# A change to a kernel

A Trainium2 kernel in raw Bass. Each change is traced through the code before it is run; then its result is given, and at the end why.

## The inputs

From the reference program:

~~~python
D_MODEL = 1024
BATCH = 1
SEQ = 256
DEPTH = 1
MEM_LEN = 256
DIFF_HEADS = 4
DIFF_HEAD_DIM = 64
DIFF_WIDTH = DIFF_HEADS * 2 * DIFF_HEAD_DIM
MOBA_HEADS = 8
MOBA_HEAD_DIM = 64
MOBA_WIDTH = MOBA_HEADS * MOBA_HEAD_DIM
MIX_WIDTH = DIFF_WIDTH + MOBA_WIDTH
MOBA_BLOCK = 256
MOBA_TOPK = 3
Q_BLOCK = 128
ROPE_THETA = 500000.0
ROT_DIM = 64 // 4
MEM_HEADS = 4
MEM_HEAD_DIM = D_MODEL // MEM_HEADS
N_EXPERTS = 32
TOP_K = 4
D_FF = D_MODEL
SWIGLU_ALPHA = 1.702
SWIGLU_LIMIT = 7.0
LN_EPS = 1e-5
RMS_EPS = 1e-5
DEEPNORM_ALPHA = (2.0 * DEPTH) ** 0.25
DEEPNORM_BETA = (8.0 * DEPTH) ** -0.25
kernel_name = "hybrid_diffattn_moba_memxattn_moe_deepnorm"
~~~

The reference program's inputs, by name, type and shape:

~~~text
x: float32 [1, 256, 1024]
mem: float32 [1, 256, 1024]
w_in: float32 [1, 1024, 3072]
diff_lambda_q1: float32 [1, 64]
diff_lambda_k1: float32 [1, 64]
diff_lambda_q2: float32 [1, 64]
diff_lambda_k2: float32 [1, 64]
diff_subln_g: float32 [1, 128]
w_mix_out: float32 [1, 1024, 1024]
ln1_g: float32 [1, 1024]
ln1_b: float32 [1, 1024]
mem_ln_g: float32 [1024]
mem_ln_b: float32 [1024]
w_mem_q: float32 [1, 1024, 1024]
w_mem_kv: float32 [1, 1024, 2048]
w_mem_o: float32 [1, 1024, 1024]
ln2_g: float32 [1, 1024]
ln2_b: float32 [1, 1024]
w_router: float32 [1, 1024, 32]
b_router: float32 [1, 32]
w_mlp1: float32 [1, 32, 1024, 2048]
b_mlp1: float32 [1, 32, 2048]
w_mlp2: float32 [1, 32, 1024, 1024]
b_mlp2: float32 [1, 32, 1024]
ln3_g: float32 [1, 1024]
ln3_b: float32 [1, 1024]
~~~

## The kernel

This version passes the check below. Parts that the changes do not touch are left out, as marked.

~~~python
from contextlib import ExitStack
import math
import numpy as np
import concourse.bass as bass
from concourse import mybir
F32 = mybir.dt.float32
F32R = mybir.dt.float32r
BF16 = mybir.dt.bfloat16
I32 = mybir.dt.int32
ALU = mybir.AluOpType
ACT = mybir.ActivationFunctionType
AX = mybir.AxisListType
ds = bass.ds
P = 128
D = 1024
S = 256
NT = S // P
KC = D // P
HD = 64
# ... lines 20 to 24 left out
MEM_SCALE = (D // MEM_HEADS) ** -0.5
ROT = 8
E = 32
TOPK = 4
SLOTS = 64
# ... lines 30 to 39 left out
PLACE = [0, 2, 4, 6, 8, 12, 10, 14, 18, 16, 20, 22]
# ... lines 41 to 46 left out
C_ID, C_IOTA, C_HOT, C_MASK, C_COS, C_SIN, C_TRI = 0, 128, 192, 225, 609, 625, 641
# ... lines 48 to 50 left out
def shape_constants():
# ... lines 52 to 61 left out
    ang = np.arange(S, dtype=np.float32)[:, None] * inv[None, :]
# ... lines 63 to 66 left out
def plan_banks():
# ... lines 68 to 72 left out
    jobs += [("S", m) for m in range(8)]
# ... lines 74 to 77 left out
    jobs += [("S", m) for m in range(8, 16)]
# ... lines 79 to 105 left out
def decoder_layer(nc, a):
# ... lines 107 to 109 left out
    with ExitStack() as ctx:
        def sb(name, shape, dt=F32):
            return ctx.enter_context(nc.sbuf_tensor(name, shape, dt))
        def sem(name):
            return ctx.enter_context(nc.semaphore(name))
        banks = [ctx.enter_context(nc.psum_tensor(f"bank{i}", [P, 512], F32)) for i in range(8)]
# ... lines 116 to 118 left out
        kmT = live[:, 0:KC * S].rearrange("p (c n) -> p c n", c=KC)
        qmT = live[:, KC * S:2 * KC * S].rearrange("p (c n) -> p c n", c=KC)
# ... lines 121 to 133 left out
        back = live[:, 3584:3840].rearrange("p (t n) -> p t n", t=NT)
        pick_w = live[:, 3840:4096].rearrange("p (t n) -> p t n", t=NT)
        pick_first = live[:, 3840:3968].rearrange("p (t n) -> p t n", t=NT)
        y_e, glu, sig, lin = (live[:, 4096 + 512 * i:4608 + 512 * i] for i in range(4))
        hidT = lin
        bias_parts = sb("bias_parts", [96, 2 * FF], BF16)
        pick = sb("pick", [P, NT, SLOTS], BF16)
        ident_b = sb("ident_b", [P, P], BF16)
        hot = sb("hot", [96, SLOTS], BF16)
        const = sb("const", [P, C_KEPT])
        pos = sb("pos", [P, NT, E + 1])
        wt = sb("wt", [P, NT, E + 1])
        stats = sb("stats", [P, 2, 2, 6])
        mv_ln = sb("mv_ln", [P, 8, 2])
        ln_s = sb("ln_s", [P, 8, 2])
        half = sb("half", [P, 8])
        small = sb("small", [P, 16])
        sweeps_i = sb("sweeps_i", [P, 1], I32)
        lam = sb("lam", [P, 8])
        top_max = sb("top_max", [P, 4, 2, GROUP])
        sums = sb("sums", [P, 4, 2, GROUP])
        recips = sb("recips", [P, 4, 2, GROUP])
        rms = sb("rms", [P, 3, 8])
        mem_s = sb("mem_s", [P, 4, MEM_HEADS, 2])
        ident = const[:, C_ID:C_ID + P]
        iota = const[:, C_IOTA:C_IOTA + SLOTS]
        ring = sb("ring", [P, 2 * NSLOT, 2048])
        ring_at = nc.sbuf_base - (2 * NSLOT) * 8192
        def at_place(name, shape, dt, place, skip=0):
            return nc.alloc_sbuf_tensor_at(name, shape, dt, offset=ring_at + 8192 * place + skip)
        qk_raw = at_place("qk_raw", [P, NT, 2, 512], F32, 3)
        qT = at_place("qT", [P, 4, S], F32, 4)
        kT = at_place("kT", [P, 4, S], F32, 4, 4096)
        v = at_place("v", [P, NT, D], F32, 6)
        aT = at_place("aT", [P, GROUP, SEG], F32, 7)
        left_m = at_place("left_m", [P, 2, KC, S], F32R, 8)
        mem_o = at_place("mem_o", [P, NT, D], F32, 10)
        bias_f = at_place("bias_f", [96, 2 * FF], F32, 10)
        vm = at_place("vm", [P, NT, D], F32, 11)
        left = at_place("left", [P, 2, KC, S], F32R, 12)
        left_o = left
        w_raw = at_place("w_raw", [P, RAW, 2, 512], F32, 14)
        w_low = at_place("w_low", [P, RAW, 2, 512], F32R, 14)
        w_high = at_place("w_high", [P, SPLIT, 2, 512], F32R, 18)
        gb = at_place("gb", [P, 2, D], F32, 21)
        h = at_place("h", [P, NT, D], F32, 22)
        last_gb = at_place("last_gb", [P, 2, D], F32, PLACE[0])
        result = at_place("result", [P, NT, D], F32, PLACE[0] + 1)
        filled_to = {}
        def in_place(name, shape, dt, place):
            size = math.prod(shape[1:]) * (2 if dt == BF16 else 4)
            at = filled_to.get(place, 0)
            filled_to[place] = at + size
            assert at + size <= 8192
            return at_place(name, shape, dt, place, at)
        trig = in_place("trig", [P, C_TRIG_END - C_KEPT], F32, 5)
        sub_g = in_place("sub_g", [P, P], F32, 5)
        lam_in = in_place("lam_in", [P, 4, HD], F32, 5)
        rope_tmp = in_place("rope_tmp", [P, 4, NT, 8, ROT], F32, 5)
        square = in_place("square", [P, P], F32, 5)
        router_in_rows = in_place("router_in_rows", [P, KC, E], F32, 5)
        router_b = in_place("router_b", [P, KC, E], F32, 5)
        cols2 = in_place("cols2", [P, 2, KC], F32, 5)
        router_sums = in_place("router_sums", [P, 2, E], F32, 5)
        ranks_early = in_place("ranks_early", [P, 2, P], BF16, 23)
# ... lines 199 to 206 stand in the diff
        x_in = [sem(f"x_in{i}") for i in range(2 * NT)]
        mem_in = [sem(f"mem_in{t}") for t in range(NT)]
        ident_in, const_in, tri_in = sem("ident_in"), sem("const_in"), sem("tri_in")
        gb_in, last_gb_in = sem("gb_in"), sem("last_gb_in")
        small_in, bias_in, router_in, b2_in = sem("small_in"), sem("bias_in"), sem("router_in"), sem("b2_in")
        unit_in = [sem(f"unit_in{i}") for i in range(RAW)]
        high_ready, low_ready = sem("high_ready"), sem("low_ready")
        unit_used = sem("unit_used")
        left_high = sem("left_high")
        bias_split = sem("bias_split")
        sums_ready, folded_ready = sem("sums_ready"), sem("folded_ready")
        first_ready, first_half, x_half_ready = sem("first_ready"), sem("first_half"), sem("x_half_ready")
        wt_ready, wt_turned, wtT_ready = sem("wt_ready"), sem("wt_turned"), sem("wtT_ready")
        bias_added = sem("bias_added")
        bias_cast, bias_rest = sem("bias_cast"), sem("bias_rest")
        pool_step, dve_step = sem("pool_step"), sem("dve_step")
        var_ready, rstd_ready, ln_ready = sem("var_ready"), sem("rstd_ready"), sem("ln_ready")
        lam_sums, lam_exp = sem("lam_sums"), sem("lam_exp")
        roped, max_ready, exp_ready, mixed = sem("roped"), sem("max_ready"), sem("exp_ready"), sem("mixed")
        squared, rms_var, rms_rstd = sem("squared"), sem("rms_var"), sem("rms_rstd")
        o_ready = sem("o_ready")
        mem_max, pm_ready = sem("mem_max"), sem("pm_ready")
        best_ready, route_exp, mask_ready = sem("best_ready"), sem("route_exp"), sem("mask_ready")
        part_ready = [sem(f"part_ready{t}") for t in range(NT)]
        rest_ready = [sem(f"rest_ready{t}") for t in range(NT)]
        sweeps_ready = sem("sweeps_ready")
        piece_in = [sem(f"piece_in{i}") for i in range(NSLOT)]
        pieces_used = sem("pieces_used")
        hot_ready, hot_used = sem("hot_ready"), sem("hot_used")
        pick_ready, pick_w_ready = sem("pick_ready"), sem("pick_w_ready")
        gathered, x_e_ready = sem("gathered"), sem("x_e_ready")
        up_done, up_read = sem("up_done"), sem("up_read")
        glu_ready, sig_ready, act_ready, hid_ready = sem("glu_ready"), sem("sig_ready"), sem("act_ready"), sem("hid_ready")
        turned, back_ready, scattered = sem("turned"), sem("back_ready"), sem("scattered")
        hid_turned, hidT_ready = sem("hid_turned"), sem("hidT_ready")
        down_done, y_ready = sem("down_done"), sem("y_ready")
        pos_moved, all_added = sem("pos_moved"), sem("all_added")
        out_written = sem("out_written")
        h1_moved, tables_moved = sem("h1_moved"), sem("tables_moved")
        def bank_for(pe, *name):
            b, n = plan[name]
            if n:
                pe.wait_ge(drained[b], n)
            return banks[b]
# ... lines 251 to 254 left out
        def wait_filled(eng, *name):
            b, n = plan[name]
            eng.wait_ge(filled[b], n + 1)
            return banks[b]
# ... lines 259 to 276 left out
        def slot(k):
            return ring[:, PLACE[k]:PLACE[k] + 2, :].rearrange("p a n -> p (a n)")
# ... lines 279 to 282 left out
        def _(sp):
# ... lines 284 to 288 left out
            def row(ap):
                return ap.broadcast_to([P, ap.shape[1]])
# ... lines 291 to 317 left out
            def free_slot(at):
                if at == 1:
                    wait_filled(sp, "Tmk", 1)
                elif at == 2:
                    wait_filled(sp, "S", 15)
                    wait_drained(sp, "S", 15)
# ... lines 324 to 342 left out
                elif at == 10:
                    wait_unit_used(sp, 63)
                    sp.wait_ge(ln_ready, 12)
                elif at == 11:
                    sp.wait_ge(h1_moved, NT)
                    sp.wait_ge(tables_moved, 2)
            def load(e, k, at):
                sp.dma_start(slot(at), expert_src(e, k)).then_inc(piece_in[at], 16)
            def wait_piece_used(before, k):
                if k == UP_PIECES - 1:
                    sp.wait_ge(up_done, before + 1)
                elif k == PIECES - 1:
                    sp.wait_ge(down_done, before + 1)
                else:
                    sp.wait_ge(pieces_used, before * (PIECES - 2) + (k + 1 if k < UP_PIECES else k))
            def prefetch(slots):
                for at in slots:
                    free_slot(at)
                    load(at // PIECES, at % PIECES, at)
            for u in range(RAW, UNITS * len(BLOCKS)):
                wait_unit_used(sp, u - RAW)
                load_unit(u)
                if u == 33:
                    sp.wait_ge(ln_ready, 4)
                    load_gains(a["ln1_g"], a["ln1_b"])
                if u == 42:
                    wait_filled(sp, "oT", 1, 1)
                    for i in range(3):
                        sp.dma_start(bias_f[E * i:E * (i + 1), :], a["b_mlp1"][0]).then_inc(bias_in, 16)
                if u == 56:
                    sp.wait_ge(ln_ready, 8)
                    load_gains(a["ln2_g"], a["ln2_b"])
                prefetch(EARLY[u] if u in EARLY else [])
            prefetch([6, 11, 7, 8, 5, 9, 10])
            def load_expert(e, before, parity, pieces=range(PIECES)):
                for k in pieces:
                    wait_piece_used(before, k)
                    load(e, k, PIECES * parity + k)
            load_expert(2, 0, 0)
            load_expert(3, 1, 1)
            with sp.Fori(1, E // 2 - 2) as i:
                for parity in range(2):
# ... lines 385 to 391 stand in the diff
            with sp.If(sweeps > 1):
                sp.wait_ge(bias_added, 1)
                with sp.Fori(0, sp.snap(sweeps - 1)) as s:
                    with sp.Fori(0, E // 2) as i:
                        for parity in range(2):
                            load_expert(sp.snap(2 * i + parity), sp.snap(s * E + 2 * i + (E - 2 + parity)), parity)
            sp.wait_ge(up_done, sp.snap(sweeps * E))
            for i, name in enumerate(("ln3_g", "ln3_b")):
                sp.dma_start(last_gb[:, i, :], row(a[name])).then_inc(last_gb_in, 16)
            for t in range(NT):
                for q in range(2):
                    sp.wait_ge(ln_ready, 12 + 2 * t + q + 1)
                    sp.dma_start(a["out"][0, P * t:P * (t + 1), 512 * q:512 * (q + 1)],
                                 result[:, t, 512 * q:512 * (q + 1)]).then_inc(out_written, 16)
            sp.wait_ge(out_written, 16 * 2 * NT)
        @block.gpsimd
        def _(pool):
            steps = [0]
            def step(ins):
                steps[0] += 1
                ins.then_inc(pool_step, 1)
                pool.wait_ge(pool_step, steps[0])
            step(pool.memset(half[:, :], -0.5))
            def inverse_root(n):
                pool.wait_ge(var_ready, n + 1)
                pool.tensor_tensor(ln_s[:, n, 1:2], ln_s[:, n, 0:1], half[:, 0:1], ALU.pow).then_inc(rstd_ready, 1)
            for n in range(2):
                inverse_root(n)
            pool.wait_ge(rms_var, 1)
            pool.tensor_tensor(rms[:, 2, :], rms[:, 1, :], half[:, :], ALU.pow).then_inc(rms_rstd, 1)
            for n in range(2, 8):
                inverse_root(n)
        @block.tensor
        def _(pe):
            def turn_rows(name, src, t, q):
                b = bank_for(pe, name, t, q)
                for j in range(4):
                    c = 4 * q + j
                    last = pe.transpose(b[:, P * j:P * (j + 1)], src[:, t, P * c:P * (c + 1)], ident)
                last.then_inc(filled_by(name, t, q), 1)
            def turned_rows(name):
                def before(c):
# ... lines 434 to 443 left out
            def project_rows(blk, act_, names, before=None, by_tile=False, between=None):
                b = [bank_for(pe, *names[t]) for t in range(NT)]
                for tiles in ([[0], [1]] if by_tile else [[0, 1]]):
                    for c in range(KC):
# ... lines 448 to 455 left out
                        for t in tiles:
                            mm = three_passes(b[t][:, :], [act_[:, part, c, P * t:P * (t + 1)] for part in range(2)],
                                              weights(u, c, slice(0, 512)), c == 0, c == KC - 1)
                            if c == KC - 1:
                                mm.then_inc(filled_by(*names[t]), 1)
                        if c % 2 and c < KC - 1 and tiles[-1] == NT - 1:
                            mm.then_inc(unit_used, 1)
            def project_cols(blk, act_, name, cb, before=None):
                b = [bank_for(pe, name, cb, j) for j in range(4)]
                for c in range(KC):
# ... lines 466 to 470 left out
                    for j in range(4):
                        mm = three_passes(b[j][:, 0:S], weights(u, c, slice(P * j, P * (j + 1))),
                                          [act_[:, part, c, :] for part in range(2)], c == 0, c == KC - 1)
                        if c == KC - 1:
                            mm.then_inc(filled_by(name, cb, j), 1)
                    if c % 2 and c < KC - 1:
                        mm.then_inc(unit_used, 1)
            def turn_heads(kind, index):
                pe.wait_ge(roped, index + 1)
                for t in range(NT):
                    b = bank_for(pe, "T" + kind, t)
                    for j in range(4):
                        last = pe.transpose(b[:, P * j:P * (j + 1)], qk_raw[:, t, index % 2, P * j:P * (j + 1)], ident)
                    last.then_inc(filled_by("T" + kind, t), 1)
            def score_pair(m):
                b = [bank_for(pe, "S", m + i) for i in range(2)]
                rows = [slice(HD * i, HD * (i + 1)) for i in range(2)]
                j = m % 8 // 2
                for i in range(2):
                    pe.matmul(b[i][:, P:SEG], qT[rows[i], j, P:S], kT[rows[i], j, :], start=True, stop=True)
                for i in range(2):
                    pe.matmul(b[i][:, 0:P], qT[rows[i], j, 0:P], kT[rows[i], j, 0:P], start=True, stop=True)\
                        .then_inc(filled_by("S", m + i), 1)
            def probs_at(j):
                return (j // 2, 2 * (j % 2)) if j < 4 else (2 + (j - 4) // 4, (j - 4) % 4)
            def turn_probs(j):
# ... lines 497 to 502 left out
                for n in range(3):
                    last = pe.transpose(b[:, P * n:P * (n + 1)], scores[:, g % 2, i, P * n:P * (n + 1)], ident)
# ... lines 505 to 583 left out
            def turn_mem_probs(hd):
                pe.wait_ge(pm_ready, hd + 1)
                b = bank_for(pe, "TP", hd)
                for mt in range(2):
                    for t in range(NT):
                        n = 2 * mt + t
                        last = pe.transpose(b[:, P * n:P * (n + 1)], pm[:, hd, t, P * mt:P * (mt + 1)], ident)
                last.then_inc(filled_by("TP", hd), 1)
            def weigh_mem(hd):
                wait_drained(pe, "TP", hd)
                b = bank_for(pe, "PM", hd)
                for i in range(2):
                    c = 2 * hd + i
                    for mt in range(2):
                        mm = pe.matmul(b[:, S * i:S * (i + 1)], vm[:, mt, P * c:P * (c + 1)], pm[:, hd, mt, :],
                                       start=(mt == 0), stop=(mt == 1))
                mm.then_inc(filled_by("PM", hd), 1)
            for cb in range(2):
# ... lines 602 to 608 left out
                for hd in (2 * cb, 2 * cb + 1):
                    b = bank_for(pe, "MS", hd)
                    for t in range(NT):
                        for i in range(2):
                            mm = pe.matmul(b[:, S * t:S * (t + 1)], qmT[:, 2 * hd + i, P * t:P * (t + 1)],
                                           kmT[:, 2 * hd + i, :], start=(i == 0), stop=(i == 1))
                    mm.then_inc(filled_by("MS", hd), 1)
# ... lines 616 to 638 left out
            def logits(t, chunks):
                b = bank_for(pe, "lg", t)
                for c in chunks:
                    if c % 4 == 0:
                        wait_drained(pe, "rT", t, c // 4)
                    mm = pe.matmul(b[:, 0:E], rT[:, c, P * t:P * (t + 1)], router_g[:, c, :],
                                   start=(c == 0), stop=(c == KC - 1))
                if chunks[-1] == KC - 1:
                    mm.then_inc(filled_by("lg", t), 1)
            def gather_first(t, q):
                for c in range(4 * q, 4 * q + 4):
                    at = 2 * P * (c // 2) + c % 2
                    mm = pe.matmul(banks[3 + 4 * q][:, SLOTS * c:SLOTS * (c + 1)], h2[:, t, at:at + 2 * P - 1:2],
                                   pick_first[:, t, :], start=(t == 0 and c % 4 == 0), stop=(t == 1 and c % 4 == 3))
                return mm
# ... lines 654 to 662 left out
            pe.wait_ge(first_ready, 1)
            pe.wait_ge(ln_ready, 10)
            gather_first(0, 0)
            b = bank_for(pe, "rank", 1)
            pe.wait_ge(mask_ready, 3)
            pe.matmul(b[:, 0:E], ones_b[:, :], mask_b[:, 0, :], start=True, stop=False)
            pe.matmul(b[:, 0:E], tri_b[:, :], mask_b[:, 1, :], start=False, stop=True)
            pe.matmul(b[:, E:2 * E], ones_b[:, :], mask_b[:, 0, :], start=True, stop=False)
            pe.matmul(b[:, E:2 * E], ones_b[:, :], mask_b[:, 1, :], start=False, stop=True)\
                .then_inc(filled_by("rank", 1), 1)
            bank_for(pe, "Y", 1, 1)
            gather_first(0, 1)
            pe.wait_ge(first_ready, 2)
            pe.wait_ge(ln_ready, 11)
            gather_first(1, 0).then_inc(first_half, 1)
            pe.wait_ge(ln_ready, 12)
            gather_first(1, 1).then_inc(gathered, 1)
            up, ty, xg = banks[0:2], banks[2], banks[3]
            acc = [[banks[4 + 2 * t + g] for g in range(2)] for t in range(NT)]
            for i in range(3):
                pe.wait_ge(drained[i], bank_jobs[i])
            def gather():
                for c in range(KC):
                    for n in range(6):
                        t, part = n // 3, n % 3
                        at = 2 * P * (c // 2) + c % 2
                        mm = pe.matmul(xg[:, SLOTS * c:SLOTS * (c + 1)], h_parts[:, t, part, at:at + 2 * P - 1:2],
                                       pick[:, t, :], start=(n == 0), stop=(n == 5))
                mm.then_inc(gathered, 1)
            def scatter(last, first=False):
                for t in range(NT):
                    for g in range(2):
                        rows = slice(64 * g, 64 * g + SLOTS)
                        mm = pe.matmul(acc[t][g][:, :], back[rows, t, :], y_e[rows, :], start=first, stop=last)
                        if last:
                            mm.then_inc(all_added, 1)
                if not last:
                    mm.then_inc(scattered, 1)
            def add_tokens(part):
                for t in range(NT):
                    for g in range(2):
                        pe.matmul(acc[t][g][:, :], ident_b[:, :], h_parts[:, t, part, 512 * g:512 * (g + 1)],
# ... lines 705 to 719 stand in the diff
                    pe.wait_ge(y_ready, before)
                for t in range(NT):
                    mm = pe.transpose(ty[:, P * t:P * (t + 1)], pick_w[:, t, :], ident)
                mm.then_inc(turned, 1)
                if before is not None:
                    pe.wait_ge(back_ready, before)
                    if second:
                        for t in range(NT):
                            for g in range(2):
                                bank_for(pe, "Y", t, g)
                    scatter(False, second)
            def gather_next(now):
                pe.wait_ge(pick_ready, now)
                gather()
            def serve(now, before, piece, first=False, second=False, tokens=False, ending=False):
                pe.wait_ge(hot_ready, now)
                pe.wait_ge(up_read, now)
                for n in range(2):
                    for g in range(2):
                        col = 1024 * g + 512 * n
                        mm = pe.matmul(up[n][64 * g:64 * g + SLOTS, :], hot[:, :], bias_parts[:, col:col + 512],
                                       start=True, stop=False)
                        if first and n == 0 and g == 0:
                            mm.then_inc(scattered, 1)
                mm.then_inc(hot_used, 1)
                pe.wait_ge(x_half_ready if first else x_e_ready, now)
                for k in range(KC):
                    if k % 2 == 0:
                        at = piece(k // 2)
                    if first and k == 4:
                        pe.wait_ge(x_e_ready, 1)
                    for n in range(2):
                        for g in range(2):
                            col = 2048 * (k % 2) + 1024 * g + 512 * n
                            mm = pe.matmul(up[n][64 * g:64 * g + SLOTS, :], x_e[:, k, :],
                                           slot(at)[:, col:col + 512], start=False, stop=(k == KC - 1))
                    if k % 2:
# ... lines 757 to 782 stand in the diff
                    for c in range(4):
                        for g in range(2):
                            mm = pe.matmul(ty[64 * g:64 * g + SLOTS, :],
                                           hidT[:, P * c + 64 * u:P * c + 64 * u + SLOTS],
                                           slot(at)[:, D * c + 512 * g:D * c + 512 * (g + 1)],
                                           start=(u == 0 and c == 0), stop=(u == 1 and c == 3))
                    mm.then_inc(pieces_used if u == 0 else down_done, 1)
            def piece_of(parity, loads):
                def piece(k):
                    pe.wait_ge(piece_in[PIECES * parity + k], loads)
                    return PIECES * parity + k
                return piece
            serve(1, None, piece_of(0, 16), first=True)
            serve(2, 1, piece_of(1, 16), second=True)
            with pe.Fori(1, E // 2 - 1) as i:
                for parity in range(2):
# ... lines 799 to 818 stand in the diff
                if i == 0:
                    act.wait_ge(bias_in, 16 * 3)
                else:
                    act.wait_ge(bias_rest, i)
                rows = slice(0, 96 - E * i)
                act.activation(bias_parts[rows, :], bias_f[rows, :], ACT.Copy)\
                    .then_inc(bias_cast if i < 2 else bias_split, 1)
            def copy_rows(name, dst, tiles):
                for t, q in tiles:
                    b = wait_filled(act, name, t, q)
                    act.activation(dst[:, 4 * q:4 * q + 4, P * t:P * (t + 1)],
                                   b[:, :].rearrange("p (c n) -> p c n", c=4), ACT.Copy).then_inc(drained_by(name, t, q), 1)
            units = [0]
            def split(count):
                for _ in range(count):
                    u = units[0]
                    units[0] += 1
                    act.wait_ge(unit_in[u % RAW], 16 * (u // RAW + 1))
                    if u >= SPLIT:
                        wait_unit_used(act, u - SPLIT)
                    act.activation(w_high[:, (u + 2) % SPLIT], w_raw[:, u % RAW], ACT.Copy).then_inc(high_ready, 1)
            def split_rows(name, dst, tiles):
                for t, q in tiles:
                    b = wait_filled(act, name, t, q)
                    act.activation(dst[:, 0, 4 * q:4 * q + 4, P * t:P * (t + 1)],
                                   b[:, :].rearrange("p (c n) -> p c n", c=4), ACT.Copy).then_inc(left_high, 1)
            def copy_to(dst, *name):
                b = wait_filled(act, *name)
                act.activation(dst, b[:, 0:512], ACT.Copy).then_inc(drained_by(*name), 1)
            def copy_heads(kind):
                for t in range(NT):
                    b = wait_filled(act, "T" + kind, t)
                    src = b[:, :].rearrange("p (j n) -> p j n", j=4)
                    to = qT if kind[1] == "q" else kT
                    act.activation(to[:, :, P * t:P * (t + 1)], src, ACT.Copy).then_inc(drained_by("T" + kind, t), 1)
            def exps(g):
                act.wait_ge(max_ready, g + 1)
                for t in range(NT):
                    for i in range(GROUP):
                        at = scores[:, g % 2, i, 0:P] if t == 0 else scores[:, g % 2, i, P:SEG]
                        last = act.activation(at, at, ACT.Exp, bias=top_max[:, g, t, i:i + 1], scale=SCALE,
                                              accum_out=sums[:, g, t, i:i + 1])
                last.then_inc(exp_ready, 1)
            def copy_probs(j):
# ... lines 863 to 865 left out
                act.activation(aT[:, j % GROUP, :], b[:, 0:SEG], ACT.Copy).then_inc(drained_by("TA", j), 1)
# ... lines 867 to 869 left out
            def copy_cols(name, cb, dst):
                for j in range(4):
                    b = wait_filled(act, name, cb, j)
                    act.activation(dst[:, 4 * cb + j, :], b[:, 0:S], ACT.Copy).then_inc(drained_by(name, cb, j), 1)
            def split_pair(hd):
                b = wait_filled(act, "PM", hd)
                act.activation(left_o[:, 0, 2 * hd:2 * hd + 2, :], b[:, :].rearrange("p (c n) -> p c n", c=2), ACT.Copy)\
# ... lines 877 to 916 left out
            def mem_exps(hd):
                b = wait_filled(act, "MS", hd)
                act.wait_ge(mem_max, hd + 1)
                for t in range(NT):
                    last = act.activation(pm[:, hd, t, :], b[:, S * t:S * (t + 1)], ACT.Exp,
# ... lines 922 to 953 left out
            copy_mem_probs(0)
            copy_mem_probs(1)
            mem_exps(2)
            mem_exps(3)
            split_pair(0)
            copy_mem_probs(2)
            split_pair(1)
            copy_mem_probs(3)
            split_pair(2)
            split_pair(3)
            split(4)
            assert units[0] == UNITS * len(BLOCKS)
            for t in range(NT):
                act.activation(h2[:, t, :], h[:, t, :], ACT.Copy).then_inc(h1_moved, 1)
            act.wait_ge(folded_ready, 1)
            act.activation(late_tables, tables_early[:, :, :], ACT.Copy).then_inc(tables_moved, 1)
            act.activation(ranks_late[:, :, :], ranks_early[:, :, :], ACT.Copy).then_inc(tables_moved, 1)
            copy_rows("rT", rT, [(0, 0), (1, 0), (0, 1), (1, 1)])
            def h_part(part, t):
                if part:
                    act.wait_ge(rest_ready[t], part)
                else:
                    act.wait_ge(ln_ready, 8 + 2 * (t + 1))
                    wait_filled(act, "lg", 1)
                act.activation(h_parts[:, t, part, :], h2[:, t, :], ACT.Copy)\
                    .then_inc(part_ready[t], 1)
            def take_tokens(q=None):
                chunks = slice(0, KC) if q is None else slice(4 * q, 4 * q + 4)
                act.activation(x_e[:, chunks, :], banks[7 if q else 3][:, :].rearrange("p (c n) -> p c n", c=KC)[:, chunks, :], ACT.Copy)\
                    .then_inc(x_half_ready if q == 0 else x_e_ready, 1)
            h_part(0, 0)
            act.wait_ge(first_half, 1)
            take_tokens(0)
            act.wait_ge(gathered, 1)
            take_tokens(1)
            act.wait_ge(best_ready, 2)
            for t in range(NT):
                last = act.activation(route[:, 2, t, :], lg[:, t, :], ACT.Exp, bias=small[:, t:t + 1], scale=1.0)
            last.then_inc(route_exp, 1)
            h_part(0, 1)
            h_part(1, 0)
# ... lines 995 to 1017 stand in the diff
        @block.vector
        def _(dve):
            steps = [0]
            def step(ins):
                steps[0] += 1
                ins.then_inc(dve_step, 1)
                dve.wait_ge(dve_step, steps[0])
            def copy_rows(name, dst, tiles):
                for t, q in tiles:
                    b = wait_filled(dve, name, t, q)
                    dve.tensor_copy(dst[:, 4 * q:4 * q + 4, P * t:P * (t + 1)],
                                    b[:, :].rearrange("p (c n) -> p c n", c=4)).then_inc(drained_by(name, t, q), 1)
            units, turns = [0], [0]
            def split(count):
                for _ in range(count):
                    u = units[0]
                    units[0] += 1
                    dve.wait_ge(high_ready, u + 1)
                    dve.tensor_tensor(w_low[:, u % RAW], w_raw[:, u % RAW], w_high[:, (u + 2) % SPLIT].bitcast(F32),
                                      ALU.subtract).then_inc(low_ready, 1)
            def low_part(dst, src, high, *name):
                turns[0] += 1
                dve.wait_ge(left_high, turns[0])
                dve.tensor_tensor(dst, src, high.bitcast(F32), ALU.subtract).then_inc(drained_by(*name), 1)
            def split_rows(name, dst, tiles):
                for t, q in tiles:
                    b = wait_filled(dve, name, t, q)
                    at = (slice(4 * q, 4 * q + 4), slice(P * t, P * (t + 1)))
                    low_part(dst[:, 1, at[0], at[1]], b[:, :].rearrange("p (c n) -> p c n", c=4),
                             dst[:, 0, at[0], at[1]], name, t, q)
            def half_stats(n, q, src):
                return dve.bn_stats(stats[:, n % 2, q, :], src)
            def variance(n):
                step(dve.bn_aggr(mv_ln[:, n, :], stats[:, n % 2, :, :].rearrange("p a b -> p (a b)")))
                dve.tensor_scalar(ln_s[:, n, 0:1], mv_ln[:, n, 1:2], EPS / ALPHA ** 2 if n >= 6 else EPS, None, ALU.add).then_inc(var_ready, 1)
            def apply_norm(n, x, src, gb=gb):
                halves = [slice(0, 512), slice(512, D)]
                for q in range(2):
                    step(dve.scalar_tensor_tensor(out=x[:, halves[q]], in0=src[q], scalar=mv_ln[:, n, 0:1],
                                                  in1=gb[:, 0, halves[q]], op0=ALU.subtract, op1=ALU.mult))
                    if q == 0:
# ... lines 1059 to 1115 left out
            def rope(index, kinds):
# ... lines 1117 to 1120 left out
                cos = trig[:, C_COS - C_KEPT:C_SIN - C_KEPT].rearrange("p (t a r) -> p t a r", t=NT, a=1).broadcast_to([P, NT, 8, ROT])
                sin = trig[:, C_SIN - C_KEPT:C_TRIG_END - C_KEPT].rearrange("p (t a r) -> p t a r", t=NT, a=1).broadcast_to([P, NT, 8, ROT])
# ... lines 1123 to 1129 left out
            def mask_group(g):
                if g >= 2:
                    wait_filled(dve, "TA", 2 * (g - 2) + 1)
                for i in range(GROUP):
                    m = GROUP * g + i
                    b = wait_filled(dve, "S", m)
                    dve.tensor_tensor(scores[:, g % 2, i, :], b[:, 0:SEG], mask, ALU.add).then_inc(drained_by("S", m), 1)
                wait_drained(dve, "S", GROUP * g + GROUP - 1)
# ... lines 1138 to 1143 left out
            def mix_group(g):
# ... lines 1145 to 1147 left out
                parts = [(i, t, slice(0, P) if t == 0 else slice(P, SEG)) for i in (0, 2) for t in range(NT)]
# ... lines 1149 to 1152 left out
                for i, t, at in parts:
                    p0 = scores[:, g % 2, i, at]
                    last = dve.scalar_tensor_tensor(out=p0, in0=p0, scalar=recips[:, g, t, i:i + 1],
# ... lines 1156 to 1175 left out
            dve.tensor_copy(ident_b[:, :], ident)
            dve.memset(ranks_early[:, 1, :], 1.0)
            dve.wait_ge(router_in, 16 * 4)
            gains = [cols2[:, i, :].rearrange("p (c a) -> p c a", a=1).broadcast_to([P, KC, E]) for i in range(2)]
# ... lines 1180 to 1218 left out
            for t in range(NT):
                for j in range(4):
                    o = mem_o[:, t, P * j:P * (j + 1)]
                    last = dve.scalar_tensor_tensor(out=o, in0=o, scalar=rms[:, 2, 4 * t + j:4 * t + j + 1], in1=sub_g[:, :],
# ... lines 1223 to 1250 left out
            def bias_left(i):
                dve.wait_ge(bias_cast, i + 1)
                rows = slice(0, 64 - E * i)
                dve.tensor_tensor(bias_f[rows, :], bias_f[rows, :], bias_parts[rows, :], ALU.subtract)\
# ... lines 1255 to 1283 left out
            def choose_weighted(e):
                twice = iota.rearrange("p (a n) -> p a n", a=1).broadcast_to([P, 2, SLOTS])
                for t in range(NT):
                    last = dve.tensor_scalar(pick_w[:, t, :].rearrange("p (a n) -> p a n", a=2), twice, pos[:, t, ds(e, 1)],
                                             wt[:, t, ds(e, 1)], ALU.is_equal, ALU.mult)
                last.then_inc(pick_w_ready, 1)
            def mark(e):
                dve.tensor_copy(hot[:, :], const[0:96, ds(C_HOT + e, 1)].broadcast_to([96, SLOTS])).then_inc(hot_ready, 1)
# ... lines 1292 to 1330 left out
            for t in range(NT):
                last = dve.tensor_scalar(wt[:, t, 0:E], route[:, 2, t, :], small[:, 4 + t:5 + t], 1.0 / ALPHA, ALU.mult, ALU.mult)
            last.then_inc(wt_ready, 1)
            dve.wait_ge(wt_ready, 1)
            step(dve.tensor_copy(wt[:, :, E:E + 1], wt[:, :, 0:1]))
            step(dve.tensor_scalar(pos[:, :, E:E + 1], pos[:, :, 0:1], -float(SLOTS), None, ALU.add))
            dve.wait_ge(gathered, 1)
# ... lines 1338 to 1345 left out
            sweeps = dve.value_load(sweeps_i[0:1, 0:1], min_val=1, max_val=S // SLOTS)
            with dve.Fori(0, sweeps) as s:
                with dve.Fori(0, E) as e:
                    now = dve.snap(s * E + e + 1)
                    nxt = dve.snap(now + 1)
                    dve.wait_ge(gathered, now)
                    choose(e + 1)
                    dve.wait_ge(up_done, now)
                    for n in range(2):
                        hid = banks[n][:, :].rearrange("p (j c) -> p j c", c=2)
                        last = dve.tensor_scalar(glu[:, S * n:S * (n + 1)], hid[:, :, 0], LIMIT, None, ALU.min)
                    last.then_inc(glu_ready, 1)
                    for n in range(2):
                        hid = banks[n][:, :].rearrange("p (j c) -> p j c", c=2)
                        last = dve.tensor_scalar(lin[:, S * n:S * (n + 1)], hid[:, :, 1], LIMIT, -LIMIT, ALU.min, ALU.max)
                    last.then_inc(up_read, 1)
                    dve.wait_ge(up_read, nxt)
                    dve.scalar_tensor_tensor(out=lin, in0=lin, scalar=1.0, in1=glu, op0=ALU.add, op1=ALU.mult)\
                        .then_inc(act_ready, 1)
                    dve.wait_ge(act_ready, now)
                    dve.wait_ge(sig_ready, now)
                    dve.tensor_tensor(glu, lin, sig, ALU.mult).then_inc(hid_ready, 1)
                    dve.wait_ge(turned, now)
                    dve.wait_ge(scattered, now)
                    dve.tensor_copy(back[:, :, :], banks[2][:, 0:S].rearrange("p (t n) -> p t n", t=NT))\
                        .then_inc(back_ready, 1)
                    choose_weighted(e + 1)
                    dve.wait_ge(hot_used, now)
# ... lines 1374 to 1377 left out
            for t in range(NT):
                for q in range(2):
                    dve.wait_ge(all_added, 2 * t + q + 1)
                    last = half_stats(6 + t, q, banks[4 + 2 * t + q][:, :])
# ... lines 1382 to 1384 left out
                apply_norm(6 + t, result[:, t, :], [banks[4 + 2 * t + q][:, :] for q in range(2)], last_gb)
_INS = ["x", "mem", "w_in", "diff_lambda_q1", "diff_lambda_k1", "diff_lambda_q2", "diff_lambda_k2", "diff_subln_g",
        "w_mix_out", "ln1_g", "ln1_b", "mem_ln_g", "mem_ln_b", "w_mem_q", "w_mem_kv", "w_mem_o", "ln2_g", "ln2_b",
        "w_router", "b_router", "w_mlp1", "b_mlp1", "w_mlp2", "b_mlp2", "ln3_g", "ln3_b"]
def kernel(**inputs):
# ... lines 1390 to 1405 left out
    args["const"] = nc.dram_tensor("in_const", c.shape, F32, kind="ExternalInput").ap()
    args["out"] = nc.dram_tensor("out", (1, S, D), F32, kind="ExternalOutput").ap()
    decoder_layer(nc, args)
    return _run(nc, [arrays], core_ids=[0]).results[0]["out"]
~~~

## The check

Each version is built for the chip and then run in the instruction-level simulator with its race detector on. The run must end, and the outputs must be finite and agree with the reference within bounds. A version can fail by a data race, a semaphore race, a deadlock, NaN or inf, wrong values, a read of memory that it has not written, or a refusal by the build. The simulator fills memory that was never written with NaN and refuses most reads of bytes that still belong to an earlier tile. The race detector takes semaphore waits and drains, with what follows from them, as order. Queue order serves between TensorE's matmuls and transposes, except in the row-tile case below; on another engine it does not order a compute instruction's write after an earlier compute instruction's read, whatever the distance. It also counts as data races, when nothing orders them, two engines on one PSUM bank and 32-partition quadrant, reads included; two matmuls from different row tiles of one tiling mode into one bank and quadrant; and two Pool instructions in which different Q7 cores both read or both write the same 16 partitions, the cores being counted from each operand's start partition. A wait on an engine's compute instruction covers its earlier compute instructions. Most reads of SBUF or PSUM bytes last written under another tensor's name are refused, padding included.

## Change 1, to the kernel above

~~~diff
--- before.py
+++ after.py
@@ -199,8 +199,8 @@
         tri = in_place("tri", [P, P], F32, 23)
         tables_early = in_place("tables_early", [P, KC + 2, E], F32, 23)
         b_router = in_place("b_router", [P, E], F32, 23)
-        b2 = at_place("b2", [E, D], F32, PLACE[0])
-        wtT = at_place("wtT", [E, S], F32, PLACE[0], 4096)
+        b2 = at_place("b2", [P, D], F32, PLACE[0])
+        wtT = at_place("wtT", [P, S], F32, PLACE[0], 4096)
         mask = trig[:, 0:SEG]
         filled = [sem(f"bank_filled{i}") for i in range(8)]
         drained = [sem(f"bank_drained{i}") for i in range(8)]
@@ -385,7 +385,8 @@
                     load_expert(sp.snap(2 * i + parity + 2), sp.snap(2 * i + parity), parity)
             load_expert(E - 2, E - 4, 0)
             wait_piece_used(E - 2, 0)
-            sp.dma_start(b2[:, :], a["b_mlp2"][0]).then_inc(b2_in, 16)
+            for i in range(2 * NT):
+                sp.dma_start(b2[E * i:E * (i + 1), :], a["b_mlp2"][0]).then_inc(b2_in, 16)
             load_expert(E - 1, E - 3, 1)
             sp.wait_ge(sweeps_ready, 1)
             sweeps = sp.value_load(sweeps_i[0:1, 0:1], min_val=1, max_val=S // SLOTS)
@@ -705,15 +706,17 @@
                                   start=False, stop=False)
             def turn_weights():
                 for t in range(NT):
-                    mm = pe.transpose(ty[0:E, P * t:P * (t + 1)], wt[:, t, 0:E], ident)
+                    four = wt[:, t:t + 1, 0:E].broadcast_to([P, 2 * NT, E])
+                    mm = pe.transpose(ty[:, P * t:P * (t + 1)], four, ident)
                 mm.then_inc(wt_turned, 1)
-            def add_down_bias(t):
-                pe.wait_ge(wtT_ready, 1)
-                pe.wait_ge(b2_in, 16)
-                for g in range(2):
-                    mm = pe.matmul(acc[t][g][:, :], wtT[:, P * t:P * (t + 1)], b2[:, 512 * g:512 * (g + 1)],
-                                   start=False, stop=False)
-                return mm
+            def add_down_bias():
+                pe.wait_ge(b2_in, 16 * 2 * NT)
+                for t in range(NT):
+                    for g in range(2):
+                        rows = slice(E * (2 * t + g), E * (2 * t + g + 1))
+                        mm = pe.matmul(acc[t][g][:, :], wtT[rows, P * t:P * (t + 1)], b2[rows, 512 * g:512 * (g + 1)],
+                                       start=False, stop=False)
+                mm.then_inc(bias_added, 1)
             def exchange(now, before, second):
                 pe.wait_ge(pick_w_ready, now)
                 if before is not None:
@@ -757,26 +760,24 @@
                         mm.then_inc(pieces_used if k < KC - 1 else up_done, 1)
                     if tokens and k % 2 and k < KC - 1:
                         add_tokens(k // 2)
-                    if ending and k == 0:
-                        gather_next(now)
                     if ending and k == 1:
                         pe.wait_ge(y_ready, before)
                         turn_weights()
-                    if ending and k == 3:
-                        add_down_bias(0)
-                    if ending and k == 5:
-                        add_down_bias(1).then_inc(bias_added, 1)
+                if ending:
+                    pe.wait_ge(wtT_ready, 1)
                 exchange(now, before, second)
-                if not ending:
+                if ending:
+                    add_down_bias()
+                else:
                     if first:
                         for t in range(NT):
                             pe.wait_ge(part_ready[t], 3)
                     gather_next(now)
                 pe.wait_ge(hid_ready, now)
+                for q in range(4):
+                    mm = pe.transpose(up[0][:, P * q:P * (q + 1)], glu[:, q:512:4], ident)
+                mm.then_inc(hid_turned, 1)
                 pe.wait_ge(back_ready, now)
-                for q in range(4):
-                    mm = pe.transpose(ty[:, P * q:P * (q + 1)], glu[:, q:512:4], ident)
-                mm.then_inc(hid_turned, 1)
                 pe.wait_ge(hidT_ready, now)
                 for u in range(2):
                     at = piece(UP_PIECES + u)
@@ -799,20 +800,24 @@
                     before = pe.snap(2 * i + parity)
                     serve(pe.snap(before + 1), before, piece_of(parity, pe.snap(16 * i + 16)))
             serve(E - 1, E - 2, piece_of(0, 8 * E), tokens=True)
-            serve(E, E - 1, piece_of(1, 8 * E), ending=True)
             pe.wait_ge(sweeps_ready, 1)
             sweeps = pe.value_load(sweeps_i[0:1, 0:1], min_val=1, max_val=S // SLOTS)
-            with pe.If(sweeps > 1):
+            serve(E, E - 1, piece_of(1, 8 * E), ending=True)
+            def last_scatter(served):
+                pe.wait_ge(y_ready, served)
+                pe.wait_ge(back_ready, served)
+                scatter(True)
+            with pe.If(sweeps < 2):
+                last_scatter(E)
+            with pe.Else():
+                gather_next(E)
                 with pe.Fori(1, sweeps) as s:
                     with pe.Fori(0, E // 2) as i:
                         for parity in range(2):
                             before = pe.snap(s * E + 2 * i + parity)
                             serve(pe.snap(before + 1), before,
                                   piece_of(parity, pe.snap(s * (8 * E) + 16 * i + 16)))
-            served = pe.snap(sweeps * E)
-            pe.wait_ge(y_ready, served)
-            pe.wait_ge(back_ready, served)
-            scatter(True)
+                last_scatter(pe.snap(sweeps * E))
         @block.scalar
         def _(act):
             def bias_part(i):
@@ -995,23 +1000,26 @@
             h_part(1, 1)
             h_part(2, 0)
             h_part(2, 1)
-            def finish_expert(now, nxt):
+            def finish_expert(now, nxt=None):
                 act.wait_ge(glu_ready, now)
                 act.activation(sig, glu, ACT.Sigmoid, scale=SW_ALPHA).then_inc(sig_ready, 1)
-                act.wait_ge(gathered, nxt)
-                take_tokens()
+                if nxt is not None:
+                    act.wait_ge(gathered, nxt)
+                    take_tokens()
                 act.wait_ge(hid_turned, now)
-                act.activation(hidT, banks[2][:, :], ACT.Copy).then_inc(hidT_ready, 1)
+                act.activation(hidT, banks[0][:, :], ACT.Copy).then_inc(hidT_ready, 1)
                 act.wait_ge(down_done, now)
                 act.activation(y_e[:, :], banks[2][:, :], ACT.Copy).then_inc(y_ready, 1)
             with act.Fori(0, E - 1) as e:
                 finish_expert(act.snap(e + 1), act.snap(e + 2))
             act.wait_ge(wt_turned, 1)
-            act.activation(wtT[:, :], banks[2][0:E, 0:S], ACT.Copy).then_inc(wtT_ready, 1)
-            finish_expert(E, E + 1)
+            act.activation(wtT[:, :], banks[2][:, 0:S], ACT.Copy).then_inc(wtT_ready, 1)
+            finish_expert(E)
             act.wait_ge(sweeps_ready, 1)
             sweeps = act.value_load(sweeps_i[0:1, 0:1], min_val=1, max_val=S // SLOTS)
             with act.If(sweeps > 1):
+                act.wait_ge(gathered, E + 1)
+                take_tokens()
                 with act.Fori(1, sweeps) as s:
                     with act.Fori(0, E) as e:
                         finish_expert(act.snap(s * E + e + 1), act.snap(s * E + e + 2))
~~~

### Trace

1. Diff, in order.
 - `b2` grows to `[P, D]` and `wtT` to `[P, S]`, both in `PLACE[0]` = place 0, at offsets 0 and 4096.
 - SP loads four copies of `b_mlp2` into `b2` (`b2_in` reaches 64).
 - `turn_weights` transposes `wt` broadcast to `[P, 4, E]`, filling `ty[:, 0:256]` (bank 2).
 - `add_down_bias` becomes four K=32 matmuls, one for each `acc` bank, and increments `bias_added` itself.
 - In `serve`, the early `gather_next`, the bias at k=3 and the bias at k=5 go. A wait on `wtT_ready` follows the k loop and the bias follows `exchange`.
 - The hidden transposes move from `ty` to `up[0]` (bank 0), and the wait on `back_ready` moves behind them.
 - The PE tail becomes `If(sweeps < 2)`/`Else`, with `gather_next(E)` only in the else arm.
 - ACT: `finish_expert` may skip its gather; `hidT` comes from bank 0; `wtT` is copied on 128 partitions; `take_tokens` moves under `sweeps > 1`.

2. Space. `b2` is 1024*4 = 4096 bytes and `wtT` 256*4 = 1024 bytes at 4096, so they end at byte 5120 of an 8192-byte place. They fit.

3. Does loading `b2` overwrite a live slot 0? SP does `wait_piece_used(E - 2, 0)`, that is `pieces_used` at least 30 experts' worth plus one piece, so piece 0 of expert 30 has been used. The four loads write partitions 0:32, 32:64, 64:96 and 96:128. PE waits `16 * 2 * NT` = 64, the full sum of all four, so every copy has landed.

4. Transposed weights. Four side-by-side copies of 32 columns give 128 output rows, so rows 32r..32r+31 hold wt transposed. The stationary operand has partition dim 0 and later dims of step 0 and 1, which is a valid form on the chip; what the builder's shape check does with the three-dimensional input is not printed. ACT copies `banks[2][:, 0:S]` after `wt_turned`. PE waits `wtT_ready` before `exchange` reuses `ty`. That closes the bank 2 conflict.

5. Row tiles. For (t, g) the rows start at 0, 32, 64 and 96, and the banks are 4, 5, 6 and 7. The Trainium skill's TensorE page allows starts 0/32/64/96. Could two row tiles of one mode meet in a bank? Each K=32 tile has its own bank; the neighbouring scatter uses K=64, another tiling mode. No same-mode pair meets.

6. Bank 0 for the hidden transposes. DVE reads `banks[0]` for `glu` and `lin`, increments `up_read`, waits `up_read` at `nxt`, and only then goes on to `hid_ready`. PE waits `hid_ready` before transposing. ACT reads bank 0 after `hid_turned`, and PE waits `hidT_ready` before the down matmuls and therefore before the next bias matmul into `up`. `hidT` aliases `lin`, whose last read by DVE precedes `hid_ready`. Ordered at both ends.

7. Bank 2 with `back_ready` moved. DVE copies `back` from bank 2; PE's next bank 2 write is now the down matmuls, which stand after both `pe.wait_ge(back_ready, now)` and `hidT_ready`. The move leaves that order intact.

8. Gather counts. `gather_first` gives `gathered` = 1; serves 1 to E-1 raise it to 32. DVE's last trip of sweep 0 waits `gathered` >= 32, which is met. ACT's `finish_expert(E)` no longer waits for 33. With one sweep, nothing printed waits for 33. With more, PE does `gather_next(E)`, giving 33, ACT takes the tokens (`x_e_ready` = 33), and serve 33 waits for 33. No cycle appears in the printed lines.

9. What did the removed bias position order? Formerly the bias matmuls stood at k=3 and k=5, before the matmul at k=7 that increments `up_done`, so any waiter on `up_done` >= 32 also knew that `b2` and `wtT` had been read. Now `add_down_bias()` stands after the k loop and after `exchange`, so after that increment.

10. Who relies on it? The place map has `last_gb = at_place("last_gb", [P, 2, D], F32, PLACE[0])`: 8192 bytes at place 0. `last_gb[:, 0, :]` covers bytes 0..4095, which are `b2`; `last_gb[:, 1, :]` covers bytes 4096..8191, which include `wtT`. SP writes it here:
 `sp.wait_ge(up_done, sp.snap(sweeps * E))`
 `sp.dma_start(last_gb[:, i, :], row(a[name]))`

11. Does another SP wait cover the bias? `sp.wait_ge(bias_added, 1)` is inside `with sp.If(sweeps > 1)`. With sweeps > 1 it runs and the order holds. With sweeps = 1 it is skipped. The earlier SP waits, `load_expert(E - 1, E - 3, 1)` and `sweeps_ready`, concern older events. `up_done` >= 32 is met at k=7 of serve 32.

12. Following sweeps = 1 in time. PE increments `up_done` to 32, then waits `wtT_ready` and runs `exchange(32, 31, False)`: `pick_w_ready`, two transposes into `ty`, `back_ready` >= 31, four 512-column scatter matmuls. Only then come the four bias reads. SP is released at the increment and its two DMAs into the same bytes can start at once. DMA and PE share no queue, and the wait on `b2_in` concerns the earlier loads only. The reads of `b2` and `wtT` are therefore unordered with the writes of `last_gb`. ACT's write of `wtT` is also no longer covered by `up_done`, since PE's `wtT_ready` wait now follows the increment.

13. Is sweeps = 1 the run's case? `sweeps` is between 1 and 4, counted in 64-slot rounds. 256 tokens with 4 choices over 32 experts average 32 per expert, half of SLOTS, so one sweep is likely though the lines computing it are left out. A heavily loaded expert above 64 tokens would take the covered arm.

14. Other tail accesses. `result` is place 1, written by DVE after `all_added`; `last_scatter` waits `y_ready` and `back_ready` at E, or at sweeps*E. These hold.

15. Weighing. The unordered overwrite of `b2` and `wtT` by `last_gb` exists on every schedule with one sweep. If the DMA lands before the bias matmuls, the read would also find bytes under another name, or wrong values; yet the missing order is the underlying and certain fault. A refusal of the broadcast transpose is only possible. The forecast is a data race between the `last_gb` load and `add_down_bias`.

Verdict before the run: it fails with a data race (chance of passing: 9 in 100).

### Result

The version was refused by the build.

~~~text
AssertionError: matmul: the stationary operand (lhsT) lowers to [[66, 128], [0, 4], [1, 32]], which must be a [K, M] pattern with exactly one free dimension (got 3 dims including the partition dim); slice or rearrange lhsT so its free dims merge (the compiler back end: "RHS AP can only have one free dimension")
  line 425, in decoder_layer: @block.tensor
  line 805, in _: serve(E, E - 1, piece_of(1, 8 * E), ending=True)
  line 765, in serve: turn_weights()
  line 710, in turn_weights: mm = pe.transpose(ty[:, P * t:P * (t + 1)], four, ident)
~~~

## Trying a fix

The build refuses the stationary operand of the transpose in `turn_weights`. The line `four = wt[:, t:t + 1, 0:E].broadcast_to([P, 2 * NT, E])` keeps a copy dim in front of the expert dim: `[66, 128]` is the partition dim (NT * (E + 1) = 66 elements a row), and `[0, 4], [1, 32]` are two free dims where one is allowed. Steps 0 and 1 cannot merge over four copies, so slicing cannot save the broadcast. The change's `four` line set this off. A repair must still put the transposed weights on all four 32-partition groups: one transpose per group, from the plain `wt[:, t, 0:E]`, supplies that without another buffer. Behind it stands the fault of steps 9 to 12: with one sweep, SP skips `bias_added` and loads `last_gb` over `b2` and `wtT`. That wait has to stand before the `If`.

~~~diff
--- before.py
+++ after.py
@@ -391,6 +391,6 @@
             sp.wait_ge(sweeps_ready, 1)
             sweeps = sp.value_load(sweeps_i[0:1, 0:1], min_val=1, max_val=S // SLOTS)
+            sp.wait_ge(bias_added, 1)
             with sp.If(sweeps > 1):
-                sp.wait_ge(bias_added, 1)
                 with sp.Fori(0, sp.snap(sweeps - 1)) as s:
                     with sp.Fori(0, E // 2) as i:
@@ -707,6 +707,6 @@
             def turn_weights():
                 for t in range(NT):
-                    four = wt[:, t:t + 1, 0:E].broadcast_to([P, 2 * NT, E])
-                    mm = pe.transpose(ty[:, P * t:P * (t + 1)], four, ident)
+                    for r in range(2 * NT):
+                        mm = pe.transpose(ty[E * r:E * (r + 1), P * t:P * (t + 1)], wt[:, t, 0:E], ident)
                 mm.then_inc(wt_turned, 1)
             def add_down_bias():
~~~

Each transpose now has one free dim of 32 and K=128, so the eight share one row tile and fill all 128 rows; the increment on the last covers them. The wait on `bias_added` orders the `last_gb` load after the bias reads in both arms, and PE's bias needs nothing that SP issues later. New risks are transposes into partitions 32, 64 and 96, and later lines the build never reached, `pe.Else()` among them. A pass is more likely than not. Chance of passing: 71 in 100.

The patched version was refused by the build.

~~~text
DOES NOT COMPILE: (Matmult: I-2855)Source Kernel "kernel:"File "kernel.py",line 710 [INTERNAL_ERROR] [NCC_IBIR151] PSUM partition on transpose matrix multiplication outputs must be 0, got partition 32 instead!
[cut]
~~~

### A second try, on top of the first

The first shape refusal is gone; the first patch fell short. The compiler back end refuses line 710 because a transpose's PSUM output must start at partition 0, and `ty[E * r:E * (r + 1), ...]` with r = 1 starts at `partition 32`; r = 2 and 3 would start at 64 and 96. The message is cut after its frames. The rule named is for transposes: the kernel's ordinary matmuls already write `ty[64 * g:64 * g + SLOTS, :]` at partition 64. A matmul computes `lhsT.T @ rhs`, so `wt[:, t, 0:E]` against `ident` gives the same transposed block in whichever 32-partition group the output names. A repair must keep all four groups, since `add_down_bias` reads rows from 0, 32, 64 and 96. A four-copy source tile would serve too, but needs a buffer and another wait.

~~~diff
--- before.py
+++ after.py
@@ -708,5 +708,6 @@
                 for t in range(NT):
                     for r in range(2 * NT):
-                        mm = pe.transpose(ty[E * r:E * (r + 1), P * t:P * (t + 1)], wt[:, t, 0:E], ident)
+                        mm = pe.matmul(ty[E * r:E * (r + 1), P * t:P * (t + 1)], wt[:, t, 0:E], ident,
+                                       start=True, stop=True)
                 mm.then_inc(wt_turned, 1)
             def add_down_bias():
~~~

Each of the eight matmuls is a closed group over 128 columns in one quadrant. The second `start=True` there clears only the bits, so the first token tile's data stay for ACT's copy. Multiplying by the identity may round slightly, which should stay within bounds. All eight use K=128, one row tile. The remaining risks are a back-end limit on a 32-column tile or on the bias operands at partition 96, and an order the simulator has not yet tried. Chance of passing: 77 in 100.

The patched version passed the check.

The run confirms that the patched program builds and passes; it was not run on a chip. The patch cures the fault: matmuls against `ident` fill all four groups. ACT copies all eight blocks, but the bias matmuls never use half of them, since `add_down_bias` takes tile t's columns from groups 2t and 2t + 1. The hoisted `bias_added` wait was not tested alone.

## Why change 1 failed

In a matmul or transpose without a DoubleRow mode, TensorE's stationary operand must reduce to one free dim. The rule comes from the build's message, and two dims with counts above 1 merge only if the outer step equals the inner count times the inner step, here 32. Before the change, `wt[:, t, 0:E]` had one free dim, and `ty[0:E, ...]` kept the transpose at partition 0. That start is the second refusal's rule, and it binds transposes, not the matmuls of the patch.

On a chip. The build refuses this version, so no program exists and nothing reaches a chip.

The trace in hindsight. Step 4 went wrong. It called the step-0 operand "a valid form on the chip" and left the builder's check as not printed, so whether its two free dims merge into one was never worked through. The Trainium skill's SBUF page, where it states that partitions come from dim 0, allows later element steps in general; that does not give TensorE's stationary operand two free dims. The printed code pointed the other way: apart from this one, the stationary operands in the printed matmul and transpose calls, `h2[:, t, at:at + 2 * P - 1:2]` and `glu[:, q:512:4]` among them, reduce to one free step.

Step 15 then ranked a race above the refusal, although a build refusal comes before any run. Steps 9 to 12 hold in the code, but no run shows that race: the failing version and the first try stopped at the build, and the patched version already has the `bias_added` wait in front of the `If`.

To carry over. When a change feeds a broadcast or multi-dim view to a TensorE transpose or matmul, write out the stationary operand's [step, count] pairs and check that its free dims merge into one; a step of 0 with a count above 1 does not merge with an inner dim whose step is not 0 and whose count is above 1. Check too that a transpose's PSUM output starts at partition 0.
